# A change to a kernel

A Trainium2 kernel in raw Bass. Each change is traced through the code before it is run; then its result is given, and at the end why.

## The inputs

From the reference program:

~~~python
D_MODEL = 1024
BATCH = 1
SEQ = 1024
DEPTH = 1
GRID_W = 64
CTX_LEN = 256
MLA_HEADS = 8
QK_NOPE = 64
QK_ROPE = 32
V_HEAD = 64
Q_LORA = 384
KV_LORA = 256
Q_BLOCK = 128
ROPE_THETA = 10000.0
MLA_SCALE = (QK_NOPE + QK_ROPE) ** -0.5
M_HEADS = 4
M_DQK = 64
M_DV = 128
CHUNK = 128
N_EXPERTS = 32
TOP_K = 4
D_FF = 1024
SWIGLU_LIMIT = 7.0
SWIGLU_ALPHA = 1.702
MOE_BLOCK = 128
EPS = 1e-6
MLA_WIDTH = MLA_HEADS * V_HEAD
MLSTM_WIDTH = M_HEADS * M_DV
MIX_WIDTH = MLA_WIDTH + MLSTM_WIDTH
IN_SPLITS = (Q_LORA, KV_LORA, QK_ROPE, M_HEADS * M_DQK, M_HEADS * M_DQK, MLSTM_WIDTH, MLSTM_WIDTH, 4 * M_HEADS)
IN_WIDTH = sum(IN_SPLITS)
kernel_name = "hybrid_mla_mlstm_moe_dit_block"
_drawn_inputs = setup_inputs
def setup_inputs(seed: int = 0) -> dict:
    key = jax.random.key(seed)
    ks = jax.random.split(key, 24)
    L, D = DEPTH, D_MODEL
    nrm = lambda k, shape, scale: jax.random.normal(k, shape, jnp.float32) * scale
    gain = lambda k, shape: 1.0 + nrm(k, shape, 0.05)
    b_gates = (nrm(ks[9], (L, 4, M_HEADS), 0.3) + jnp.array([0.0, 3.0, 0.0, 3.0], jnp.float32)[None, :, None]).reshape(L, 4 * M_HEADS)
    return {
        "x": nrm(ks[0], (BATCH, SEQ, D), 1.0),
        "c": nrm(ks[1], (BATCH, D), 1.0),
        "ctx": nrm(ks[2], (BATCH, CTX_LEN, D), 1.0),
        "c_ctx": nrm(ks[3], (D,), 1.0),
        "w_mod": nrm(ks[4], (L, D, 6 * D), D ** -0.5),
        "b_mod": nrm(ks[5], (L, 6 * D), 0.01),
        "norm1_g": gain(ks[6], (L, D)),
        "w_in": nrm(ks[7], (L, D, IN_WIDTH), D ** -0.5),
        "b_gates": b_gates,
        "q_norm_g": gain(ks[8], (L, Q_LORA)),
        "w_uq": nrm(ks[10], (L, Q_LORA, MLA_HEADS * (QK_NOPE + QK_ROPE)), Q_LORA ** -0.5),
        "kv_norm_g": gain(ks[11], (L, KV_LORA)),
        "w_ukv": nrm(ks[12], (L, KV_LORA, MLA_HEADS * (QK_NOPE + V_HEAD)), KV_LORA ** -0.5),
        "m_norm_g": gain(ks[13], (L, MLSTM_WIDTH)),
        "w_out": nrm(ks[14], (L, MIX_WIDTH, D), MIX_WIDTH ** -0.5),
        "norm2_g": gain(ks[15], (L, D)),
        "router_w": nrm(ks[16], (L, D, N_EXPERTS), D ** -0.5),
        "router_b": nrm(ks[17], (L, N_EXPERTS), 0.01),
        "w_gu": nrm(ks[18], (L, N_EXPERTS, D, 2 * D_FF), D ** -0.5),
        "b_gu": nrm(ks[19], (L, N_EXPERTS, 2 * D_FF), 0.01),
        "w_down": nrm(ks[20], (L, N_EXPERTS, D_FF, D), D_FF ** -0.5),
        "b_down": nrm(ks[21], (L, N_EXPERTS, D), 0.01),
        "final_norm_g": gain(ks[22], (D,)),
    }
def setup_inputs(seed=0):
    import zlib
    import numpy as np
    out = dict(_drawn_inputs(seed))
    spreads = {}
    factors = {'q_norm_g': 6.347, 'router_b': 3.201, 'b_gu': 8.0, 'b_down': 8.0}
    for name, (base, spread) in spreads.items():
        noise = np.random.default_rng([zlib.crc32(name.encode()), seed]).standard_normal(out[name].shape)
        drawn = base * np.exp(spread * noise) if base else spread * noise
        out[name] = __import__('jax').numpy.asarray(drawn.astype(out[name].dtype))
    for name, factor in factors.items():
        out[name] = (out[name] * factor).astype(out[name].dtype)
    return out
~~~

## The kernel

This version passes the check below. Parts that the changes do not touch are left out, as marked.

~~~python
from collections import namedtuple
from contextlib import contextmanager
import numpy as np
import concourse.bass as bass
from concourse import mybir
F32 = mybir.dt.float32
F32R = mybir.dt.float32r
BF16 = mybir.dt.bfloat16
I32 = mybir.dt.int32
U32 = mybir.dt.uint32
ALU = mybir.AluOpType
ACT = mybir.ActivationFunctionType
AX = mybir.AxisListType
P = 128
D = 1024
KD = D // P
# ... lines 17 to 23 left out
QL, KVL, NOPE, ROPE, VH, HEADS = 384, 256, 64, 32, 64, 8
MH, MQK, MV = 4, 64, 128
NE, TOPK, FF = 32, 4, 1024
# ... lines 27 to 60 left out
    def at(self, name, shape, dt, offset):
        return self.nc.alloc_sbuf_tensor_at(name, shape, dt, offset=offset)
# ... lines 63 to 70 left out
    WIDE = 2 * D
    with semaphores(nc, "modulation") as sem:
        s_rows, s_id = sem("c_rows_in"), sem("ident_ready")
        s_cd, s_ct, s_exp = sem("mod_chain_dve"), sem("c_cols_ready"), sem("exp_ready")
# ... lines 75 to 198 left out
        s_ca, s_cd = sem("proj_chain_act"), sem("proj_chain_dve")
# ... lines 200 to 589 left out
                def columns(pair):
                    dve.wait_ge(s_qc, pair + 1)
                    src = PS[:, G0:G0 + 3, :].rearrange("p b (x d r) -> p (b x) d r", d=2, r=32)
                    for q in range(2):
                        for d in range(2):
                            ins = dve.tensor_copy(m.qcol[:, 2 * pair + q, :, 4 * d:4 * d + 4], src[:, q * NT:(q + 1) * NT, d, 0:MH])
                    if pair:
                        ins = dve.tensor_copy(m.dcol[:, :, :], PS[:, G0 + 2, 256:256 + 4 * NT].rearrange("p (c t) -> p c t", c=4))
                    ins.then_inc(s_qcd, 1)
# ... lines 599 to 792 left out
        s_cd = sem("mlstm_chain_dve")
        s_msk, s_e, s_kw, s_qw = sem("gate_rows_masked"), sem("weights_ready"), sem("k_weighted"), sem("scaled_q_ready")
        s_st, s_pt, s_u, s_num = sem("scores_done"), sem("weighted_scores_ready"), sem("kv_products_done"), sem("numerators_done")
        s_c, s_h, s_pre = sem("state_updated"), sem("h_written"), sem("attention_inputs_in")
        (m.hsum,), end = m.run(m.W, [("hsum", [P, TX, MH * MV], F32)])
        (ptt0, ptt1, ewt0, ewt1, qw0, qw1, other, small), end = m.run(end, [
            ("ptt0", [P, MH, P], F32), ("ptt1", [P, MH, P], F32), ("ewt0", [P, MH, P], F32), ("ewt1", [P, MH, P], F32),
            ("qw0", [P, 2, P], F32), ("qw1", [P, 2, P], F32), ("other", [P, MH * MV], F32), ("small", [P, 3, MH], F32)])
# ... lines 801 to 810 left out
        EARLY = [(wq0[:, :, 0:NOPE + ROPE], uq[:, :, 0, :]), (wk0[:, :, :], ukv[:, :, 0, 0:NOPE]),
                 (wv[:, 0, :, :], ukv[:, 0, :, NOPE:]), (wv[:, 1, :, :], ukv[:, 1, :, NOPE:]),
                 (cst_tab[NOPE:NOPE + ROPE, :], a["cs_tabT"]), (cst_tab[96:128, :], a["sn_tabT"]),
                 (wq1[:, :, 0:NOPE + ROPE], uq[:, :, 1, :]), (wk1[:, :, :], ukv[:, :, 1, 0:NOPE])]
# ... lines 815 to 933 left out
def phase_attention(nc, a, m, PS):
    DQ = NOPE + ROPE
    NQ = SEQ // P
    HALF = SEQ // 2
    NST = 2 * NT
    S0, T0, O0, R0 = 0, 3, 6, 7
    HQ = NQ // 2
    AUG = DQ + HQ
# ... lines 942 to 950 left out
        s_gv, s_gl, s_gr, s_gc = sem("mlstm_square_sums"), sem("mlstm_log"), sem("mlstm_rstd_raw"), sem("mlstm_gate_chain")
# ... lines 952 to 1335 left out
def phase_output(nc, a, m, PS):
    with semaphores(nc, "output") as sem:
        s_pad, s_bi, s_bp = sem("padding_rows_stored"), sem("expert_biases_in"), sem("expert_bias_parts")
        s_x = [sem("x_in0"), sem("x_in1")]
        s_cd, s_sel = sem("out_chain_dve"), sem("group_selector_ready")
# ... lines 1341 to 1356 left out
        (selg, part), end = m.run(m.out_early_end, [("selg", [P, NE], F32), ("part", [P, P], F32)])
# ... lines 1358 to 1368 left out
        (m.bias3, m.logits), end = m.run(BIAS_AT, [("bias3", [96, 2 * FF], BF16), ("logits", [P, TX, NE], F32)])
# ... lines 1370 to 1380 left out
        with nc.Block() as block:
# ... lines 1382 to 1539 left out
            def _(pe):
# ... lines 1541 to 1595 left out
                        h2_transposes(t - 1, 1 - j)
                logit_parts(TX - 2)
                logits(TX - 2)
# ... lines 1599 to 1604 stand in the diff
NWIDE0 = N192 + 2
N32 = NWIDE0 + 3
C_ONE, NS = 3 * NPAIR, 30
NBLK = C_ONE + NX + NS
GRID_W = 256
G_CAP, G_COL, G_VISIT, G_KEY = 139, 140, 141, 144
BIAS_AT = 197536
TABLES_AT = BIAS_AT + 4 * FF
# ... lines 1613 to 1619 stand in the diff
    narrow = [(64, 3 * p + 2, 2 * p + 1) for p in [*range(N192, NWIDE0), *range(N32, NPAIR)]]
    least = [(32, 3 * p + 2, 2 * p + 1) for p in range(NWIDE0, N32)]
    for r, place in enumerate(wide + mixed + alone + full + narrow + least + [(192, 0, 0)]):
# ... lines 1623 to 1638 left out
def phase_route(nc, a, m, PS):
    TK = TX * TOPK
    with semaphores(nc, "route") as sem:
        s_cd = sem("route_chain_dve")
# ... lines 1643 to 1647 left out
        s_cs, s_tp = sem("column_selectors_ready"), sem("token_pairs_ready")
# ... lines 1649 to 1664 left out
        more, end = m.run(end, [
            ("rowsel", [P, TK, P], F32), ("colsel", [P, TK, NBLK], F32), ("pairs", [P, TK, 2, NBLK], F32),
            ("b1d", [NE, NE], F32), ("b1c", [NE, 1], F32), ("cmpT", [NE, NS], F32), ("nbi", [P, NE], I32), ("ohg", [P, TK, NE], F32),
            ("blk", [P, NE + NS], F32), ("tokf", [P, NBLK], F32), ("empty", [P, NBLK], F32),
            ("zeros", [P, NE], F32), ("key", [P, NE], F32), ("above", [P, NE, NE], F32), ("place", [P, NE], F32),
            ("plan", [NE, 2, NE], F32), ("expm", [NE, NE], F32), ("expr", [NE, 1], F32), ("visitm", [NE, NE], F32),
# ... lines 1671 to 1679 left out
        (m.tokens, m.gates, m.table, m.esel), m.free = m.run(TABLES_AT, [
            ("tokens", [P, NBLK], I32), ("gates", [P, NBLK], F32), ("table", [P, NE + NS + 1], I32), ("esel", [96, NE + NS], BF16)])
# ... lines 1682 to 1688 left out
        with nc.Block() as block:
# ... lines 1690 to 1772 left out
            def _(dve):
# ... lines 1774 to 1850 left out
                second = slice(1, C_ONE, 3)
                chain.done(dve.scalar_tensor_tensor(out=tokf[:, second], in0=empty[:, second], scalar=float(P), in1=tokf[:, second],
# ... lines 1853 to 1859 stand in the diff
FULL = (Part(0, 0, (6, 7), (0, 1), (4, 5), 6, 7),)
# ... lines 1861 to 1868 stand in the diff
    ALPHA = 1.702
    DN = 4
    with semaphores(nc, "experts") as sem:
        s_w = m.s_w
        s_hi, s_lo, s_used, s_gb = sem("chunk_hi_ready"), sem("chunk_lo_ready"), sem("chunks_used"), sem("g2_rows_in")
        s_xg, s_sc = sem("rows_gathered"), sem("rows_added")
        s_step, s_yf, s_pc, s_cd = sem("indirect_dma_may_start"), sem("y_free"), sem("index_copied"), sem("linear_clamped")
        s_sel, s_g, s_sg, s_gc = sem("selector_ready"), sem("gate_clamped"), sem("silu_ready"), sem("gate_column_ready")
        s_h, s_tp, s_eh, s_el = sem("hidden_ready"), sem("transposed"), sem("transpose_hi_kept"), sem("transpose_kept")
        s_bias, s_y = sem("selector_used"), sem("y_ready")
# ... lines 1879 to 1882 left out
        x_at = end
# ... lines 1884 to 1887 left out
        xTr = [m.at(f"xTr{p}", [P, KD, P // 2], F32, x_at + 4096 * p) for p in range(2)]
        (hTh0, hTh1, hTl0, hTl1), end = m.run(HIDDEN_AT, [
            ("hTh0", [P, KD, P], F32R), ("hTh1", [P, KD, P], F32R), ("hTl0", [P, KD, P], F32R), ("hTl1", [P, KD, P], F32R)])
# ... lines 1891 to 1898 stand in the diff
        xg, y, hid = m.xg, (y0, y1), (hid0, hid1)
        xTh, xTl, hTh, hTl = (xTh0, xTh1), (xTl0, xTl1), (hTh0, hTh1), (hTl0, hTl1)
        idxg, idxs, gcol = (idxg0, idxg1), (idxs0, idxs1), (gcol0, gcol1)
# ... lines 1902 to 1906 left out
        rows = m.at("rows", [P, TX, D], F32, W0 + 5 * 8192)
# ... lines 1908 to 1922 left out
        whv, wlv, wrv = ([s.rearrange("p (k g n) -> p k g n", k=2, g=2) for s in ws] for ws in (wh, wl, w))
# ... lines 1924 to 1929 left out
            return v * n + n
        def turned(bank):
# ... lines 1932 to 1937 stand in the diff
        def tile_cols(part, u):
            n = D // part.tiles
            return slice(n * u, n * u + n)
        with nc.Block() as block:
            @block.sync
            def _(sp):
                sp.dma_start(g2bc[:, :], a["mod"][0:1, M_G2:M_G2 + D].to_broadcast([P, D])).then_inc(s_gb, 16)
# ... lines 1945 to 1999 left out
            def _(pool):
                n1 = last_block(pool)
                def gather(col, parts, read, copied):
                    pool.wait_ge(s_tp, read)
                    for p in range(parts):
                        pool.tensor_copy(idxg[p][:, :], m.tokens[:, bass.ds(col + p, 1)]).then_inc(s_pc, 1)
                    pool.wait_ge(s_pc, copied)
                    for p in range(parts):
                        pool.sem_inc(s_step, 1)
                        pool.indirect_dma_start(out=xg[p][:, :], out_offset=None, in_=a["h2"],
                                                in_offset=bass.IndirectOffsetOnAxis(ap=idxg[p][:, 0:1], axis=0)).then_inc(s_xg, 16)
                def scatter(col, rows_of, v, copied, done, chunks_of_next=0):
                    for p in range(len(rows_of)):
                        pool.tensor_copy(idxs[p][:, :], m.tokens[:, bass.ds(col + p, 1)]).then_inc(s_pc, 1)
                    pool.wait_ge(s_pc, copied)
                    pool.wait_ge(s_y, v + 2)
                    if chunks_of_next:
                        pool.wait_ge(s_used, (v + 1) * NW + chunks_of_next)
                    for p, n in enumerate(rows_of):
                        pool.sem_inc(s_step, 1)
                        pool.indirect_dma_start(out=a["acc"], out_offset=bass.IndirectOffsetOnAxis(ap=idxs[p][0:n, 0:1], axis=0),
# ... lines 2021 to 2051 stand in the diff
                for t in range(TX):
                    col = slice(t, t + 1)
                    pool.wait_ge(s_v, t + 1)
# ... lines 2055 to 2058 left out
                    pool.tensor_tensor(rs[:, col], rs[:, col], rt[:, col], ALU.mult).then_inc(s_rn, 1)
            @block.tensor
            def _(pe):
                n1 = last_block(pe)
                def turn_rows(banks, half):
                    for p, bank in enumerate(banks[half]):
                        for q in range(4):
                            k = 4 * half + q
                            ins = pe.transpose(PS[:, bank, q * P:(q + 1) * P], xg[p][:, k * P:(k + 1) * P], m.ident[:, :])
                    ins.then_inc(s_tp, 1)
# ... lines 2069 to 2077 left out
                def bias(part, j):
                    b = part.second if j else part.first
                    if part.tiles:
                        both = m.bias3.rearrange("r (g n) -> r g n", g=2)
                        n = H // part.tiles
                        for u in range(part.tiles):
                            mm = pe.matmul(PS[tile_rows(part, u), b[0], 0:2 * n], sel[:, 0:P // part.tiles], both[:, :, H * j + n * u:H * j + n * u + n],
# ... lines 2085 to 2091 stand in the diff
                    end = c % 4 == 3 and kk == 1
                    if part.tiles:
                        n = H // part.tiles
# ... lines 2095 to 2159 left out
                def visit(v, split, parts, following, rows_in, y_before=4):
# ... lines 2161 to 2165 left out
                    for c in range(NW):
# ... lines 2167 to 2198 left out
                        if c == (9 if raw else 8) and not alone:
                            pe.wait_ge(s_h, 2 * v + 2)
# ... lines 2201 to 2203 left out
                            continue
                        if c == 9 and following:
                            pe.wait_ge(s_xg, rows_in)
# ... lines 2207 to 2224 stand in the diff
                def down_biases(t):
                    s = 2 * (t % 4)
                    if t >= 4:
# ... lines 2228 to 2252 left out
            def _(act):
                n1 = last_block(act)
                def rows_kept(half, parts, banks, which):
                    act.wait_ge(s_tp, which)
                    for part in sorted(parts, key=lambda part: not part.tiles):
                        p, ks = part.n, slice(4 * half, 4 * half + 4)
                        if part.tiles:
# ... lines 2260 to 2265 stand in the diff
                        p, bank, ks = part.n, part.upper if half else part.lower, slice(4 * half, 4 * half + 4)
                        if part.tiles:
                            act.activation(hTr[p][:, ks, 0:P // part.tiles], folded(bank, part.tiles), ACT.Copy, scale=1.0 / ALPHA).then_inc(s_eh, 1)
                        else:
                            act.activation(hTh[p][:, ks, :], turned(bank), ACT.Copy, scale=1.0 / ALPHA).then_inc(s_eh, 1)
                def split(c, v, used, by=s_used):
                    act.wait_ge(s_w[c], landed(v, c))
                    if used is not None:
                        act.wait_ge(by, used)
                    act.activation(wh[c % SLOTS][:, :], w[c][:, :], ACT.Copy).then_inc(s_hi, 1)
# ... lines 2276 to 2280 left out
                def silus(parts, j, before):
                    for p, part in enumerate(parts):
                        n = H // part.tiles if part.tiles else H
                        act.wait_ge(s_g, before + (len(parts) * j + p + 1))
                        act.activation(hid[p][:, 0:n], hid[p][:, 0:n], ACT.Silu).then_inc(s_sg, 1)
                def bias_parts():
                    act.wait_ge(s_bd, 48)
# ... lines 2288 to 2294 stand in the diff
                        else:
                            split(c, v, v * NW + (c - SLOTS + 1))
                    def ahead(c):
                        if next_split and nth is not None:
                            split(c, v + 1, nth * NW + (NW + c - SLOTS + 1), s_parts)
                        elif next_split:
                            split(c, v + 1, v * NW + (NW + c - SLOTS + 1))
                    this(3)
                    this(4)
                    this(5)
# ... lines 2305 to 2348 stand in the diff
                    act.wait_ge(s_y, NV + n1 + (g + 2))
                    act.activation(yh[:, cols], y0[:, cols], ACT.Copy).then_inc(s_yh, 1)
                def squares(t):
                    act.wait_ge(s_sum, t + 1)
                    act.activation(sqj[:, :], rows[:, t, :], ACT.Square, accum_out=ss[:, t:t + 1]).then_inc(s_ss, 1)
# ... lines 2354 to 2365 left out
            def _(dve):
                n1 = last_block(dve)
                def turn_kept(dst, half, parts, banks, which, scale=1.0):
                    hi, lo = dst
                    raw = sum(part.tiles > 0 for part in parts)
                    for part in parts:
                        p, ks = part.n, slice(4 * half, 4 * half + 4)
                        if not part.tiles:
                            dve.wait_ge(s_eh, which + (raw + p + 1))
# ... lines 2375 to 2385 stand in the diff
                split(1, 2)
                split(2, 3)
                dve.sem_inc(s_y, 1)
# ... lines 2389 to 2420 left out
                def columns(parts, v, col):
                    for part in parts:
                        p = part.n
                        if part.tiles:
                            for u in range(part.tiles):
                                ins = dve.tensor_copy(gcol[p][tile_rows(part, u), :], m.gates[tile_rows(part, 0), bass.ds(col + p, 1)])
                        else:
                            ins = dve.tensor_copy(gcol[p][:, :], m.gates[:, bass.ds(col + p, 1)])
# ... lines 2429 to 2435 stand in the diff
                    dve.wait_ge(s_gc, v + 1)
                    for part in parts:
                        p, b = part.n, part.down
                        if part.tiles:
                            for u in range(part.tiles):
                                up, cols = tile_rows(part, u), tile_cols(part, u)
                                ins = dve.scalar_tensor_tensor(out=y[p][tile_rows(part, 0), cols], in0=PS[up, b[0], 0:D // part.tiles], scalar=gcol[p][up, :],
                                                               in1=g2bc[up, cols], op0=ALU.mult, op1=ALU.mult)
                        else:
# ... lines 2445 to 2451 stand in the diff
                        if next_split:
                            split(c, n_split * NW + (NW + c + 1))
# ... lines 2454 to 2474 left out
                    if next_split:
                        turn_kept(xT, 0, following, banks[0], n_eh + 2 * n)
                        ahead(0)
                        turn_kept(xT, 1, following, banks[1], n_eh + (2 * n + len(following)))
# ... lines 2479 to 2492 stand in the diff
                    columns(parts, v, col)
                    selector(v)
                    keep_hidden(0, parts[0].lower)
                    clamped(parts, 1, v, before, None)
# ... lines 2497 to 2505 stand in the diff
                    else:
# ... lines 2507 to 2530 stand in the diff
                dve.tensor_tensor(bparts[NE:2 * NE, :], braw[NE:2 * NE, :], bparts[NE:2 * NE, :].bitcast(F32), ALU.subtract).then_inc(s_bk, 1)
                dve.wait_ge(s_gk, 1)
                dve.tensor_tensor(gparts[2 * NE:, :, :], graw[2 * NE:, :, :], gparts[2 * NE:, :, :].bitcast(F32), ALU.subtract).then_inc(s_gk, 1)
# ... lines 2534 to 2536 left out
                dve.wait_ge(s_used, (n1 + NV) * NW + NW)
# ... lines 2538 to 2565 left out
def build_program(nc, a, last=9):
# ... lines 2567 to 2574 left out
    (m.ident, m.cols, m.s1x, m.s1c, m.csilu, m.eps, m.bgates, m.cs_tab, m.sn_tab), end = m.run(SB0, [
        ("ident", [P, P], F32), ("cols", [P, N_COLS], F32), ("s1x", [P, KD], F32), ("s1c", [P, KD], F32),
        ("csilu", [P, KD, 32], F32), ("eps", [P, 1], F32), ("bgates", [P, 16], F32),
        ("cs_tab", [P, NT, ROPE], F32), ("sn_tab", [P, NT, ROPE], F32)])
# ... lines 2579 to 2589 left out
    with nc.psum_tensor("PS", [P, 8, 512], F32) as PS:
# ... lines 2591 to 2597 left out
    row, col = (t // 64).astype(np.float32), (t % 64).astype(np.float32)
    pairs = ROPE // 4
# ... lines 2600 to 2638 left out
~~~

## The check

Each version is built for the chip and then run in the instruction-level simulator with its race detector on. The run must end, and the outputs must be finite and agree with the reference within bounds. A version can fail by a data race, a semaphore race, a deadlock, NaN or inf, wrong values, a read of memory that it has not written, or a refusal by the build. The simulator fills memory that was never written with NaN and refuses most reads of bytes that still belong to an earlier tile.

## Change 1, to the kernel above

~~~diff
--- before.py
+++ after.py
@@ -1599,6 +1599,9 @@
                 h2_transposes(TX - 1, 1)
                 logit_parts(TX - 1)
                 logits(TX - 1)
+Part = namedtuple("Part", "n tiles first second down lower upper")
+Moving = namedtuple("Moving", "rows parts")
+EARLY, LATE = (Moving(rows, (Part(0, 0, (0, 2), (4, 6), (0, 1), None, None), Part(1, 0, (1, 3), (5, 7), (2, 3), None, None))) for rows in (240, 212))
 NW = 12
 NPAIR, NBIG, NX = 14, 8, 4
 N192, NV = NPAIR - NBIG, 2 * NPAIR
@@ -1613,7 +1616,7 @@
 HIDDEN_AT = 204416
 def visit_plan():
     cap, col, visit = np.zeros(NE), np.zeros(NE), np.zeros(NE)
-    wide = [(256, 3 * p, 2 * p) for p in range(NWIDE0, NPAIR)]
+    wide = [((EARLY if p < N32 else LATE).rows, 3 * p, 2 * p) for p in range(NWIDE0, NPAIR)]
     mixed = [(192 if p + 1 < NWIDE0 else 160, 3 * p, 2 * p) for p in range(1, NWIDE0)]
     alone = [(128, C_ONE + x, NV + x) for x in range(NX)]
     full = [(128, 3 * p + 2, 2 * p + 1) for p in range(N192)]
@@ -1853,7 +1856,6 @@
                                                     op0=ALU.mult, op1=ALU.add))
                 dve.tensor_scalar(m.tokens[:, :], tokf[:, :], -1.0, None, ALU.add).then_inc(s_tok, 1)
                 chain.done(dve.tensor_copy(m.gates[:, :], PS[:, 2, NBLK:2 * NBLK]))
-Part = namedtuple("Part", "n tiles first second down lower upper")
 WIDE = (Part(0, 0, (0, 1), (4, 5), (0, 1), 0, 6), Part(1, 0, (2, 3), (6, 7), (2, 3), 1, 7))
 MIXED = (Part(0, 0, (0, 1), (4, 5), (0, 1), 0, 6), Part(1, 2, (2,), (6,), (2,), 1, 7))
 SHORT = (Part(0, 0, (0, 1), (4, 5), (0, 1), 0, 6), Part(1, 4, (2,), (6,), (2,), 1, 7))
@@ -1861,8 +1863,11 @@
 NARROW = (Part(0, 2, (6,), (0,), (4,), 6, 7),)
 LEAST = (Part(0, 4, (6,), (5,), (4,), 6, 7),)
 SPILL = (Part(0, 0, (0, 1), (2, 3), (4, 5), 6, 7),)
-FOR_BIG, FOR_SMALL, FOR_SPILL = ((0, 1), (2, 3)), ((4,), (5,)), ((6,), (7,))
+FOR_BIG, FOR_MOVING, FOR_SMALL, FOR_SPILL = ((0, 1), (2, 3)), ((0, 1), (5, 6)), ((4,), (5,)), ((6,), (7,))
 N_SPLIT = 2 * N192 + NBIG
+def turns_before(i):
+    return 6 * i + (2 * NWIDE0 + 2)
+TURNS_PAIRED = turns_before(NPAIR)
 def phase_experts(nc, a, m, PS):
     H = FF // 2
     SLOTS = 3
@@ -1891,8 +1896,12 @@
         hTr = [m.at(f"hTr{p}", [P, KD, P // 2], F32, HIDDEN_AT + 4096 * p) for p in range(2)]
         lin = [m.at(f"lin{p}", [P, H], F32, HIDDEN_AT + 8192 + 4096 * p + 2048) for p in range(2)]
         g2bc = m.at("g2bc", [P, D], F32, end + 4096)
+        xTm = m.at("xTm", [P, KD, 2, 2 * P], F32R, x_at)
+        hidm = m.at("hidm", [P, 2, 2, 2 * P], F32, x_at + 16384)
+        hTm = m.at("hTm", [P, KD, 2, 2 * P], F32R, HIDDEN_AT)
+        linm = m.at("linm", [P, 2, 2, 2 * P], F32, HIDDEN_AT + 8192)
         (sel, idxg0, idxg1, idxs0, idxs1, gcol0, gcol1, epsf), end = m.run(m.free, [
-            ("sel", [96, P], BF16), ("idxg0", [P, 1], I32), ("idxg1", [P, 1], I32), ("idxs0", [P, 1], I32), ("idxs1", [P, 1], I32),
+            ("sel", [96, 2 * P], BF16), ("idxg0", [P, 1], I32), ("idxg1", [P, 1], I32), ("idxs0", [P, 1], I32), ("idxs1", [P, 1], I32),
             ("gcol0", [P, 1], F32), ("gcol1", [P, 1], F32), ("epsf", [P, 1], F32)])
         assert end <= HIDDEN_AT
         y0 = m.at("y0", [P, D], F32, SB0 + 512)
@@ -1932,6 +1941,10 @@
             return PS[:, bank, :].rearrange("p (q n) -> p q n", q=4)
         def folded(bank, tiles):
             return PS[:, bank, 0:4 * P // tiles].rearrange("p (q n) -> p q n", q=4)
+        def pair(bank, n):
+            return PS[:, bank, :].rearrange("p (b n) -> p b n", b=2)[:, :, 0:n]
+        def token_cols(p, rows):
+            return slice(P * p, min(P * p + P, rows))
         def tile_rows(part, u):
             n = P // part.tiles
             return slice(n * u, n * u + n)
@@ -2021,31 +2034,31 @@
                                                 in_=y[p][0:n, :], in_offset=None, compute_op=ALU.add).then_inc(s_sc, 16)
                     pool.wait_ge(s_sc, done)
                     pool.sem_inc(s_yf, 1)
-                def big(i, second, chunks_of_next=0):
-                    gather(3 * i + 3, 2, 8 * i + 6, 6 * i + 3)
+                def big(i, second, turns, chunks_of_next=0):
+                    gather(3 * i + 3, 2, turns, 6 * i + 3)
                     scatter(3 * i, (P, second), 2 * i, 6 * i + 5, 48 * i + 32, chunks_of_next)
-                def small(i, n):
-                    gather(3 * i + 5, 1, 8 * i + 10, 6 * i + 6)
+                def small(i, n, turns):
+                    gather(3 * i + 5, 1, turns, 6 * i + 6)
                     scatter(3 * i + 2, (n,), 2 * i + 1, 6 * i + 7, 48 * i + 48)
                 pool.memset(epsf[:, :], EPS).then_inc(s_ep, 1)
                 pool.sem_inc(s_yf, 1)
                 gather(2, 1, 2, 1)
                 with pool.Fori(0, N192) as i:
-                    big(i, P // 2)
-                    small(i, P)
+                    big(i, P // 2, 8 * i + 6)
+                    small(i, P, 8 * i + 10)
                 for i in range(N192, NWIDE0):
-                    big(i, P // 2 if i + 1 < NWIDE0 else P // 4)
-                    small(i, P // 2)
+                    big(i, P // 2 if i + 1 < NWIDE0 else P // 4, 8 * i + 6)
+                    small(i, P // 2, 8 * i + 10)
                 with pool.Fori(NWIDE0, N32) as i:
-                    big(i, P, chunks_of_next=9)
-                    small(i, P // 4)
+                    big(i, EARLY.rows - P, 6 * i + (2 * NWIDE0 + 4), chunks_of_next=9)
+                    small(i, P // 4, 6 * i + (2 * NWIDE0 + 8))
                 with pool.Fori(N32, NPAIR - 1) as i:
-                    big(i, P)
-                    small(i, P // 2)
-                big(NPAIR - 1, P)
+                    big(i, LATE.rows - P, 6 * i + (2 * NWIDE0 + 4))
+                    small(i, P // 2, 6 * i + (2 * NWIDE0 + 8))
+                big(NPAIR - 1, LATE.rows - P, 6 * (NPAIR - 1) + (2 * NWIDE0 + 4))
                 scatter(C_ONE - 1, (P // 2,), NV - 1, 6 * NPAIR, 48 * NPAIR)
                 with pool.Fori(0, n1) as i:
-                    gather(i + (C_ONE + 1), 1, 4 * i + (4 * NV + 2), 2 * i + (6 * NPAIR + 1))
+                    gather(i + (C_ONE + 1), 1, 4 * i + TURNS_PAIRED, 2 * i + (6 * NPAIR + 1))
                     scatter(i + C_ONE, (P,), i + NV, 2 * i + (6 * NPAIR + 2), 16 * i + (48 * NPAIR + 16))
                 pool.sem_inc(s_added, 1)
                 newton = Chain(pool, s_nw)
@@ -2085,7 +2098,7 @@
                                            start=True, stop=False)
                     else:
                         for g in range(2):
-                            mm = pe.matmul(PS[:, b[g], :], sel[:, :], m.bias3[:, FF * g + H * j:FF * g + H * j + H], start=True, stop=False)
+                            mm = pe.matmul(PS[:, b[g], :], sel[:, 0:P], m.bias3[:, FF * g + H * j:FF * g + H * j + H], start=True, stop=False)
                     return mm
                 def gate_up(part, c, kk):
                     b, k, s = part.second if c >= 4 else part.first, 2 * (c % 4) + kk, c % SLOTS
@@ -2207,18 +2220,76 @@
                             turn_rows(following, 0)
                         if c == 10 and following and parts is not LEAST:
                             turn_rows(following, 1)
+                def moving(v, split, how, rows_in):
+                    n = how.rows
+                    def block(j, g, b):
+                        part = how.parts[b // 2]
+                        bank, at = (part.second if j else part.first)[g], 2 * P * (b % 2)
+                        return PS[:, bank, at:at + n]
+                    def biases(j):
+                        for g in range(2):
+                            for b in range(4):
+                                at = FF * g + H * j + P * b
+                                mm = pe.matmul(block(j, g, b), m.bias3[:, at:at + P], sel[:, 0:n], start=b % 2 == 0, stop=False, skip_group_check=True)
+                        return mm
+                    def gate_up_blocks(c, kk):
+                        j, k, s = c // 4, 2 * (c % 4) + kk, c % SLOTS
+                        for b in range(4):
+                            for g in range(2):
+                                out = block(j, g, b)
+                                pe.matmul(out.unsqueeze(1).to_broadcast([P, 2, n]), whv[s][:, kk, g, P * b:P * b + P], xTm[:, k, :, 0:n], start=False, stop=False, skip_group_check=True)
+                                mm = pe.matmul(out, wlv[s][:, kk, g, P * b:P * b + P], xTm[:, k, 0, 0:n], start=False, stop=k == KD - 1, skip_group_check=True)
+                        return mm
+                    def down_tile(part, c, kk):
+                        k, s = 2 * (c - 8) + kk, c % SLOTS
+                        cols = token_cols(part.n, n)
+                        for x, ws in ((0, whv), (0, wlv), (1, whv)):
+                            for g in range(2):
+                                mm = pe.matmul(PS[0:cols.stop - cols.start, part.down[g], :], hTm[:, k, x, cols], ws[s][:, kk, g, :],
+                                               start=k == 0 and x == 0 and ws is whv, stop=k == KD - 1 and x == 1)
+                        return mm
+                    pe.wait_ge(s_sel, v + 1)
+                    pe.wait_ge(s_el, 4 * v + 1)
+                    biases(0)
+                    for c in range(NW):
+                        pe.wait_ge(s_lo, split * NW + (c + 1))
+                        if c == 2:
+                            pe.wait_ge(s_el, 4 * v + 2)
+                        if c == 4:
+                            pe.wait_ge(s_y, v + 1)
+                            biases(1).then_inc(s_bias, 1)
+                        if c == 8:
+                            pe.wait_ge(s_el, 4 * v + 3)
+                        if c == 10:
+                            pe.wait_ge(s_el, 4 * v + 4)
+                        if c < 8:
+                            for kk in range(2):
+                                mm = gate_up_blocks(c, kk)
+                        else:
+                            for part in (how.parts if c % 2 == 0 else how.parts[::-1]):
+                                for kk in range(2):
+                                    mm = down_tile(part, c, kk)
+                        mm.then_inc(s_used, 1)
+                        if c == 9:
+                            pe.wait_ge(s_h, 2 * v + 2)
+                            pe.wait_ge(s_xg, rows_in)
+                            turn_rows(FOR_SMALL, 0)
+                        if c == 10:
+                            turn_rows(FOR_SMALL, 1)
                 with pe.Fori(0, N192) as i:
                     mixed(2 * i, i, 2 * i, 48 * i + 16)
                     visit(2 * i + 1, 2 * i + 1, FULL, FOR_BIG, 48 * i + 48)
                 for i in range(N192, NWIDE0):
                     mixed(2 * i, i, i + N192, 48 * i + 16, MIXED if i + 1 < NWIDE0 else SHORT)
-                    visit(2 * i + 1, None, NARROW, FOR_BIG, 48 * i + 48)
+                    visit(2 * i + 1, None, NARROW, FOR_BIG if i + 1 < NWIDE0 else FOR_MOVING, 48 * i + 48)
                 with pe.Fori(NWIDE0, N32) as i:
-                    visit(2 * i, i + N192, WIDE, FOR_SMALL, 48 * i + 16)
-                    visit(2 * i + 1, None, LEAST, FOR_BIG, 48 * i + 48)
-                with pe.Fori(N32, NPAIR) as i:
-                    visit(2 * i, i + N192, WIDE, FOR_SMALL, 48 * i + 16)
-                    visit(2 * i + 1, None, NARROW, FOR_BIG, 48 * i + 48)
+                    moving(2 * i, i + N192, EARLY, 48 * i + 16)
+                    visit(2 * i + 1, None, LEAST, FOR_MOVING, 48 * i + 48)
+                with pe.Fori(N32, NPAIR - 1) as i:
+                    moving(2 * i, i + N192, LATE, 48 * i + 16)
+                    visit(2 * i + 1, None, NARROW, FOR_MOVING, 48 * i + 48)
+                moving(2 * NPAIR - 2, NPAIR - 1 + N192, LATE, 48 * NPAIR - 32)
+                visit(NV - 1, None, NARROW, FOR_BIG, 48 * NPAIR)
                 with pe.Fori(0, n1) as i:
                     visit(i + NV, i + N_SPLIT, SPILL, FOR_SPILL, 16 * i + (48 * NPAIR + 16), y_before=8)
                 visit(n1 + NV, n1 + N_SPLIT, SPILL, None, None, y_before=8)
@@ -2260,6 +2331,11 @@
                             act.activation(xTr[p][:, ks, :], turned(banks[p])[:, :, 0:64], ACT.Copy).then_inc(s_eh, 1)
                         else:
                             act.activation(xTh[p][:, ks, :], turned(banks[p]), ACT.Copy).then_inc(s_eh, 1)
+                def moving_rows_kept(half, how, which):
+                    act.wait_ge(s_tp, which)
+                    for part in how.parts:
+                        cols, ks = token_cols(part.n, how.rows), slice(4 * half, 4 * half + 4)
+                        act.activation(xTm[:, ks, 0, cols], turned(FOR_MOVING[half][part.n])[:, :, 0:cols.stop - cols.start], ACT.Copy).then_inc(s_eh, 1)
                 def hidden_kept(half, parts, which):
                     act.wait_ge(s_tp, which)
                     for part in sorted(parts, key=lambda part: not part.tiles):
@@ -2288,7 +2364,7 @@
                     act.activation(bparts[:, :], braw[:, :], ACT.Copy).then_inc(s_bk, 1)
                     act.wait_ge(s_gd, 48)
                     act.activation(gparts[:, :, :], graw[:, :, :], ACT.Copy).then_inc(s_gk, 1)
-                def visit(v, parts, before, following, banks, next_split, last=False, nth=None):
+                def visit(v, parts, before, following, banks, next_split, turns, last=False, nth=None):
                     def this(c):
                         if nth is not None:
                             split(c, v, nth * NW + (c - SLOTS + 1), s_parts)
@@ -2305,44 +2381,79 @@
                     this(6)
                     silus(parts, 0, before)
                     this(7)
-                    hidden_kept(0, parts, 4 * v + 3)
+                    hidden_kept(0, parts, turns + 1)
                     this(8)
                     this(9)
                     this(10)
                     silus(parts, 1, before)
-                    hidden_kept(1, parts, 4 * v + 4)
+                    hidden_kept(1, parts, turns + 2)
                     this(11)
                     if last:
                         bias_parts()
                     if following and next_split:
-                        rows_kept(0, following, banks[0], 4 * v + 5)
+                        rows_kept(0, following, banks[0], turns + 3)
                         ahead(0)
-                        rows_kept(1, following, banks[1], 4 * v + 6)
+                        rows_kept(1, following, banks[1], turns + 4)
                         ahead(1)
                         ahead(2)
-                def narrow(v, parts, before, following=WIDE):
+                def moving(v, how, before):
+                    n = how.rows
+                    def this(c):
+                        split(c, v, v * NW + (c - SLOTS + 1))
+                    def silus(j):
+                        for p in range(2):
+                            act.wait_ge(s_g, before + (2 * j + p + 1))
+                            act.activation(hidm[:, p, :, 0:n], hidm[:, p, :, 0:n], ACT.Silu).then_inc(s_sg, 1)
+                    def hidden_parts(j):
+                        act.wait_ge(s_h, 2 * v + (j + 1))
+                        for p in range(2):
+                            k = 4 * j + 2 * p
+                            act.activation(hTm[:, k:k + 2, 0, 0:n], hidm[:, p, :, 0:n], ACT.Copy, scale=1.0 / ALPHA).then_inc(s_eh, 1)
+                    this(3)
+                    this(4)
+                    this(5)
+                    this(6)
+                    silus(0)
+                    this(7)
+                    hidden_parts(0)
+                    this(8)
+                    this(9)
+                    this(10)
+                    silus(1)
+                    hidden_parts(1)
+                    this(11)
+                def narrow(v, parts, before, following, turns):
+                    def rows(half, which):
+                        if following in (EARLY, LATE):
+                            moving_rows_kept(half, following, which)
+                        else:
+                            rows_kept(half, following, FOR_BIG[half], which)
                     silus(parts, 0, before)
                     silus(parts, 1, before)
                     split(0, v + 1, None)
-                    rows_kept(0, following, FOR_BIG[0], 4 * v + (4 if parts is LEAST else 5))
+                    rows(0, turns + (2 if parts is LEAST else 3))
                     split(1, v + 1, None)
-                    rows_kept(1, following, FOR_BIG[1], 4 * v + 6)
+                    rows(1, turns + 4)
                     split(2, v + 1, None)
                 with act.Fori(0, N192) as i:
-                    visit(2 * i, MIXED, 6 * i, FULL, FOR_SMALL, True, nth=i)
-                    visit(2 * i + 1, FULL, 6 * i + 4, MIXED, FOR_BIG, True)
+                    visit(2 * i, MIXED, 6 * i, FULL, FOR_SMALL, True, 8 * i + 2, nth=i)
+                    visit(2 * i + 1, FULL, 6 * i + 4, MIXED, FOR_BIG, True, 8 * i + 6)
                 for i in range(N192, NWIDE0):
-                    visit(2 * i, MIXED if i + 1 < NWIDE0 else SHORT, 6 * i, None, None, False, nth=i)
-                    narrow(2 * i + 1, NARROW, 6 * i + 4, MIXED if i + 1 < NWIDE0 else WIDE)
-                with act.Fori(NWIDE0, N32) as i:
-                    visit(2 * i, WIDE, 6 * i, None, None, False)
-                    narrow(2 * i + 1, LEAST, 6 * i + 4)
-                with act.Fori(N32, NPAIR) as i:
-                    visit(2 * i, WIDE, 6 * i, None, None, False)
-                    narrow(2 * i + 1, NARROW, 6 * i + 4)
+                    visit(2 * i, MIXED if i + 1 < NWIDE0 else SHORT, 6 * i, None, None, False, 8 * i + 2, nth=i)
+                    narrow(2 * i + 1, NARROW, 6 * i + 4, MIXED if i + 1 < NWIDE0 else EARLY, 8 * i + 6)
+                with act.Fori(NWIDE0, N32 - 1) as i:
+                    moving(2 * i, EARLY, 6 * i)
+                    narrow(2 * i + 1, LEAST, 6 * i + 4, EARLY, 6 * i + (2 * NWIDE0 + 4))
+                moving(2 * N32 - 2, EARLY, 6 * (N32 - 1))
+                narrow(2 * N32 - 1, LEAST, 6 * (N32 - 1) + 4, LATE, 6 * (N32 - 1) + (2 * NWIDE0 + 4))
+                with act.Fori(N32, NPAIR - 1) as i:
+                    moving(2 * i, LATE, 6 * i)
+                    narrow(2 * i + 1, NARROW, 6 * i + 4, LATE, 6 * i + (2 * NWIDE0 + 4))
+                moving(2 * NPAIR - 2, LATE, 6 * (NPAIR - 1))
+                narrow(NV - 1, NARROW, 6 * (NPAIR - 1) + 4, WIDE, 6 * (NPAIR - 1) + (2 * NWIDE0 + 4))
                 with act.Fori(0, n1) as i:
-                    visit(i + NV, SPILL, 2 * i + 6 * NPAIR, SPILL, FOR_SPILL, True)
-                visit(n1 + NV, SPILL, 2 * n1 + 6 * NPAIR, None, None, False, last=True)
+                    visit(i + NV, SPILL, 2 * i + 6 * NPAIR, SPILL, FOR_SPILL, True, 4 * i + TURNS_PAIRED)
+                visit(n1 + NV, SPILL, 2 * n1 + 6 * NPAIR, None, None, False, 4 * n1 + TURNS_PAIRED, last=True)
                 act.preload_act_table_set("natural_log_exp_and_others")
                 for g in range(2):
                     cols = slice(512 * g, 512 * g + 512)
@@ -2375,11 +2486,18 @@
                             ins = dve.scalar_tensor_tensor(out=lo[p][:, ks, :], in0=turned(banks[p]), scalar=scale, in1=hi[p][:, ks, :].bitcast(F32),
                                                            op0=ALU.mult, op1=ALU.subtract)
                     ins.then_inc(s_el, 1)
+                def moving_rows_low(half, how, which):
+                    for part in how.parts:
+                        cols, ks = token_cols(part.n, how.rows), slice(4 * half, 4 * half + 4)
+                        dve.wait_ge(s_eh, which + (part.n + 1))
+                        ins = dve.tensor_tensor(xTm[:, ks, 1, cols], turned(FOR_MOVING[half][part.n])[:, :, 0:cols.stop - cols.start],
+                                                xTm[:, ks, 0, cols].bitcast(F32), ALU.subtract)
+                    ins.then_inc(s_el, 1)
                 def split(c, done):
                     dve.wait_ge(s_hi, done)
                     dve.tensor_tensor(wl[c % SLOTS][:, :], w[c][:, :], wh[c % SLOTS][:, :].bitcast(F32), ALU.subtract).then_inc(s_lo, 1)
                 xT, hT = (xTh, xTl), (hTh, hTl)
-                dve.tensor_copy(sel[:, :], m.esel[:, 0:1].to_broadcast([96, P])).then_inc(s_sel, 1)
+                dve.tensor_copy(sel[:, :], m.esel[:, 0:1].to_broadcast([96, 2 * P])).then_inc(s_sel, 1)
                 split(0, 1)
                 turn_kept(xT, 0, MIXED, FOR_BIG[0], 0)
                 turn_kept(xT, 1, MIXED, FOR_BIG[1], 2)
@@ -2429,7 +2547,7 @@
                     ins.then_inc(s_gc, 1)
                 def selector(v):
                     dve.wait_ge(s_bias, v + 1)
-                    dve.tensor_copy(sel[:, :], m.esel[:, bass.ds(v + 1, 1)].to_broadcast([96, P])).then_inc(s_sel, 1)
+                    dve.tensor_copy(sel[:, :], m.esel[:, bass.ds(v + 1, 1)].to_broadcast([96, 2 * P])).then_inc(s_sel, 1)
                 def result(parts, v):
                     dve.wait_ge(s_used, v * NW + NW)
                     dve.wait_ge(s_yf, v + 1)
@@ -2445,7 +2563,7 @@
                             ins = dve.scalar_tensor_tensor(out=y[p].rearrange("p (g n) -> p g n", g=2), in0=PS[:, b[0]:b[0] + 2, :], scalar=gcol[p][:, :],
                                                            in1=g2bc.rearrange("p (g n) -> p g n", g=2), op0=ALU.mult, op1=ALU.mult)
                     ins.then_inc(s_y, 1)
-                def visit(v, col, parts, before, n_split, n_eh, following, banks, next_split, last=False, nth=None):
+                def visit(v, col, parts, before, n_split, n_eh, following, banks, next_split, turns, last=False, nth=None):
                     def this(c):
                         split(c, n_split * NW + (c + 1))
                     def ahead(c):
@@ -2479,14 +2597,74 @@
                         ahead(1)
                     else:
                         for half in range(2):
-                            dve.wait_ge(s_tp, 4 * v + (5 + half))
-                            dve.tensor_copy(xTr[0][:, 4 * half:4 * half + 4, :], turned(banks[half][0])[:, :, 0:64]).then_inc(s_el, 1)
+                            raw_rows_kept(half, banks, turns + (3 + half))
                     result(parts, v)
                     ahead(2)
-                def narrow(v, parts, col, before, n_split, n_eh, following=WIDE):
+                def raw_rows_kept(half, banks, which):
+                    dve.wait_ge(s_tp, which)
+                    dve.tensor_copy(xTr[0][:, 4 * half:4 * half + 4, :], turned(banks[half][0])[:, :, 0:64]).then_inc(s_el, 1)
+                def moving(v, col, how, before, n_split, n_eh, turns):
+                    n = how.rows
+                    def clamps(j):
+                        dve.wait_ge(s_used, v * NW + (4 * j + 4))
+                        for part in how.parts:
+                            dve.tensor_scalar(hidm[:, part.n, :, 0:n], pair((part.second if j else part.first)[0], n), 7.0, ALPHA, ALU.min, ALU.mult).then_inc(s_g, 1)
+                        for part in how.parts:
+                            dve.tensor_scalar(linm[:, part.n, :, 0:n], pair((part.second if j else part.first)[1], n), 7.0, -7.0, ALU.min, ALU.max).then_inc(s_cd, 1)
+                    def products(j):
+                        for p in range(2):
+                            dve.wait_ge(s_cd, before + (2 * j + p + 1))
+                            dve.wait_ge(s_sg, before + (2 * j + p + 1))
+                            ins = dve.scalar_tensor_tensor(out=hidm[:, p, :, 0:n], in0=linm[:, p, :, 0:n], scalar=1.0, in1=hidm[:, p, :, 0:n], op0=ALU.add, op1=ALU.mult)
+                        ins.then_inc(s_h, 1)
+                    def hidden_low(j):
+                        for p in range(2):
+                            k = 4 * j + 2 * p
+                            dve.wait_ge(s_eh, n_eh + (2 * j + p + 1))
+                            ins = dve.scalar_tensor_tensor(out=hTm[:, k:k + 2, 1, 0:n], in0=hidm[:, p, :, 0:n], scalar=1.0 / ALPHA, in1=hTm[:, k:k + 2, 0, 0:n].bitcast(F32),
+                                                           op0=ALU.mult, op1=ALU.subtract)
+                        ins.then_inc(s_el, 1)
+                    def results():
+                        dve.wait_ge(s_used, v * NW + NW)
+                        dve.wait_ge(s_yf, v + 1)
+                        dve.wait_ge(s_gc, v + 1)
+                        for part in how.parts:
+                            p, b = part.n, part.down
+                            up = slice(0, min(P, n - P * p))
+                            ins = dve.scalar_tensor_tensor(out=y[p][up, :].rearrange("p (g n) -> p g n", g=2), in0=PS[up, b[0]:b[0] + 2, :], scalar=gcol[p][up, :],
+                                                           in1=g2bc[up, :].rearrange("p (g n) -> p g n", g=2), op0=ALU.mult, op1=ALU.mult)
+                        ins.then_inc(s_y, 1)
+                    def this(c):
+                        split(c, n_split * NW + (c + 1))
+                    this(3)
+                    this(4)
+                    this(5)
+                    clamps(0)
+                    this(6)
+                    products(0)
+                    this(7)
+                    hidden_low(0)
+                    this(8)
+                    this(9)
+                    clamps(1)
+                    products(1)
+                    columns(how.parts, v, col)
+                    selector(v)
+                    this(10)
+                    hidden_low(1)
+                    this(11)
+                    for half in range(2):
+                        raw_rows_kept(half, FOR_SMALL, turns + (1 + half))
+                    results()
+                def narrow(v, parts, col, before, n_split, n_eh, following, turns):
                     tiles = parts[0].tiles
+                    def rows(half, which):
+                        if following in (EARLY, LATE):
+                            moving_rows_low(half, following, which)
+                        else:
+                            turn_kept(xT, half, following, FOR_BIG[half], which)
                     def keep_hidden(half, bank):
-                        dve.wait_ge(s_tp, 4 * v + (3 + (2 * half if parts is LEAST else half)))
+                        dve.wait_ge(s_tp, turns + (1 + (2 * half if parts is LEAST else half)))
                         dve.tensor_scalar(hTr[0][:, 4 * half:4 * half + 4, 0:P // tiles], folded(bank, tiles), 1.0 / ALPHA, None, ALU.mult).then_inc(s_el, 1)
                     clamped(parts, 0, v, before, None)
                     hidden(parts, 0, before)
@@ -2497,9 +2675,9 @@
                     hidden(parts, 1, before)
                     keep_hidden(1, parts[0].upper)
                     split(0, n_split * NW + 1)
-                    turn_kept(xT, 0, following, FOR_BIG[0], n_eh)
+                    rows(0, n_eh)
                     split(1, n_split * NW + 2)
-                    turn_kept(xT, 1, following, FOR_BIG[1], n_eh + 2)
+                    rows(1, n_eh + 2)
                     if parts is LEAST:
                         split(2, n_split * NW + 3)
                         result(parts, v)
@@ -2507,24 +2685,26 @@
                         result(parts, v)
                         split(2, n_split * NW + 3)
                 with dve.Fori(0, N192) as i:
-                    visit(2 * i, 3 * i, MIXED, 6 * i, 2 * i, 12 * i + 4, FULL, FOR_SMALL, True, nth=i)
-                    visit(2 * i + 1, 3 * i + 2, FULL, 6 * i + 4, 2 * i + 1, 12 * i + 10, MIXED, FOR_BIG, True)
+                    visit(2 * i, 3 * i, MIXED, 6 * i, 2 * i, 12 * i + 4, FULL, FOR_SMALL, True, 8 * i + 2, nth=i)
+                    visit(2 * i + 1, 3 * i + 2, FULL, 6 * i + 4, 2 * i + 1, 12 * i + 10, MIXED, FOR_BIG, True, 8 * i + 6)
                 for i in range(N192, NWIDE0):
                     eh = 8 * i + 4 * N192
-                    visit(2 * i, 3 * i, MIXED if i + 1 < NWIDE0 else SHORT, 6 * i, i + N192, eh + 4, None, FOR_SMALL, False, nth=i)
-                    narrow(2 * i + 1, NARROW, 3 * i + 2, 6 * i + 4, i + (N192 + 1), eh + 8, MIXED if i + 1 < NWIDE0 else WIDE)
-                with dve.Fori(NWIDE0, N32) as i:
-                    eh = 8 * i + 4 * N192
-                    visit(2 * i, 3 * i, WIDE, 6 * i, i + N192, eh + 4, None, FOR_SMALL, False)
-                    narrow(2 * i + 1, LEAST, 3 * i + 2, 6 * i + 4, i + (N192 + 1), eh + 8)
-                with dve.Fori(N32, NPAIR) as i:
-                    eh = 8 * i + 4 * N192
-                    visit(2 * i, 3 * i, WIDE, 6 * i, i + N192, eh + 4, None, FOR_SMALL, False)
-                    narrow(2 * i + 1, NARROW, 3 * i + 2, 6 * i + 4, i + (N192 + 1), eh + 8)
+                    visit(2 * i, 3 * i, MIXED if i + 1 < NWIDE0 else SHORT, 6 * i, i + N192, eh + 4, None, FOR_SMALL, False, 8 * i + 2, nth=i)
+                    narrow(2 * i + 1, NARROW, 3 * i + 2, 6 * i + 4, i + (N192 + 1), eh + 8, MIXED if i + 1 < NWIDE0 else EARLY, 8 * i + 6)
+                def moving_pair(i, how, small, following):
+                    eh, turns = 8 * i + 4 * N192, 6 * i + (2 * NWIDE0 + 2)
+                    moving(2 * i, 3 * i, how, 6 * i, i + N192, eh + 4, turns)
+                    narrow(2 * i + 1, small, 3 * i + 2, 6 * i + 4, i + (N192 + 1), eh + 8, following, turns + 2)
+                with dve.Fori(NWIDE0, N32 - 1) as i:
+                    moving_pair(i, EARLY, LEAST, EARLY)
+                moving_pair(N32 - 1, EARLY, LEAST, LATE)
+                with dve.Fori(N32, NPAIR - 1) as i:
+                    moving_pair(i, LATE, NARROW, LATE)
+                moving_pair(NPAIR - 1, LATE, NARROW, WIDE)
                 E0 = 12 * N192 + 8 * NBIG
                 with dve.Fori(0, n1) as i:
-                    visit(i + NV, i + C_ONE, SPILL, 2 * i + 6 * NPAIR, i + N_SPLIT, 4 * i + (E0 + 4), SPILL, FOR_SPILL, True)
-                visit(n1 + NV, n1 + C_ONE, SPILL, 2 * n1 + 6 * NPAIR, n1 + N_SPLIT, 4 * n1 + (E0 + 4), None, None, False, last=True)
+                    visit(i + NV, i + C_ONE, SPILL, 2 * i + 6 * NPAIR, i + N_SPLIT, 4 * i + (E0 + 4), SPILL, FOR_SPILL, True, 4 * i + TURNS_PAIRED)
+                visit(n1 + NV, n1 + C_ONE, SPILL, 2 * n1 + 6 * NPAIR, n1 + N_SPLIT, 4 * n1 + (E0 + 4), None, None, False, 4 * n1 + TURNS_PAIRED, last=True)
                 dve.wait_ge(s_lo, (n1 + N_SPLIT) * NW + NW)
                 dve.tensor_copy(tokl[:, :], m.tokens[:, bass.ds(n1 + C_ONE, 1)]).then_inc(s_oh, 1)
                 dve.wait_ge(s_bk, 1)
~~~

### Trace

1. Hunks in order.
- `Part` moves up. New `Moving`, `EARLY` (rows 240), `LATE` (rows 212), with first banks (0,2)/(1,3), second (4,6)/(5,7), down (0,1)/(2,3).
- `visit_plan`: wide cap goes from 256 to 240 or 212.
- `FOR_MOVING` = banks (0,1) then (5,6); `turns_before`, `TURNS_PAIRED`.
- SBUF: `xTm`, `hidm`, `hTm`, `linm` over old regions; `sel` doubles to [96, 256].
- Helpers `pair`, `token_cols`.
- Pool: the s_tp values become parameters, and the second scatter takes 112 or 84 rows.
- PE: `bias` slices `sel[:, 0:P]`; `moving` replaces the WIDE visits.
- ACT and DVE: `moving`, the row keepers, `turns` arguments, loops with the last trips peeled.

2. Names. NPAIR=14, N192=6, NWIDE0=8, N32=11. `EARLY` in the mLSTM phase is assigned inside that function, so it is local there and the module name survives. `following in (EARLY, LATE)` compares tuples; WIDE and MIXED compare unequal at their first element.

3. s_tp. Two turns come before visit 0, then four per ordinary visit, so pair 8 starts at 66. `moving` makes no hidden transposes, only `turn_rows(FOR_SMALL, 0)` and `(…, 1)`: 2, and the narrow visit 4. Before pair i the count is 66+6(i-8) = 6i+18, matching `6 * i + (2 * NWIDE0 + 2)`. For i=8, Pool's big gather waits 68 and the small one 72; for i=13, big waits 98. After the pairs: 102 = `TURNS_PAIRED`. ACT narrow at i=8 uses turns 68: LEAST turns lower 69, rows0 70, upper 71, rows1 72; `rows(0, turns + 2)`, `rows(1, turns + 4)` and `1 + 2 * half` agree.

4. s_eh, s_el, s_g, s_cd. Rows give 2+2 and `hidden_parts` 2+2, so s_eh gains 8 per pair; at i=8, eh=88, rows 89-92, hidden 93-96, and DVE waits `n_eh + (2*j+p+1)` = 93..96. Next rows use eh+8=96, then 98. s_el: rows are 4v+1 and 4v+2, `hidden_low` 4v+3 and 4v+4, as PE waits. s_g and s_cd: four in `moving`, two in narrow, `before` = 6i. s_y, s_gc, s_sel and s_bias rise by one per visit, s_h by two. Rows-in: 48*14-32 = 640 = 48*13+16. Every count fits.

5. Can the engines block each other in `moving`? DVE does chunks 3,4,5, then `clamps(0)` on used 4; PE gets there with lo 4. ACT `this(6)` needs used 4, then silu on s_g, which DVE raises before its `this(6)`. ACT `this(7)` needs used 5; PE's c=4 waits `s_y, v+1`, raised by the previous result, earlier on DVE. PE c=8 waits `hidden_low(0)`, before DVE's 8. `clamps(1)` needs used 8; ACT's 8, 9, 10 need used 6, 7, 8. `this(11)` needs used 9. PE c=10 needs `hidden_low(1)`, whose inputs precede it, and DVE's row waits come after. Pool's chunks_of_next=9 waits on a narrow chunk that needs no later scatter. No cycle.

6. PSUM at the entry. Does `biases(0)` hit a live bank? It writes 0-3 after s_el 4v+1, so row half 0 (banks 0,1) is read by both engines; from pair 9 on, banks 2,3 last held the earlier moving results, covered by s_y in the narrow visit. Row half 1 is now in 5,6, read before c=2 passes. `biases(1)` writes 4-7: 4 is covered by s_y v+1, 5 and 6 by s_el 4v+2, and 7 by the narrow upper copy.

7. PSUM inside. Down writes 0-3 after s_el 4v+3, hence after `clamps(0)`. Small turns in 4 and 5 follow `s_h, 2v+2`, after `clamps(1)` read 4-7. In a following LEAST, first=6 is free; second=5 is written at c=4, after the raw copy that c=2 is expected to await; the body of `visit` there is left out. FOR_MOVING half 1 in 5,6 comes after LEAST's second and lower copies, as s_h 2v+2 implies. ACT and DVE row copies alternate banks under s_eh.

8. `has_written`. Blocks b=0 and b=1 share a bank at columns 0 and 256. `start=b % 2 == 0` clears the bank and overwrites 0:n; b=1 finds clear bits and overwrites. The Trainium skill's PSUM page names this idiom, first_mm only on the first matmul with disjoint columns. Later matmuls all use start False. Down: start holds once per bank (k=0, x=0, whv), and 112 or 84 output rows match the DVE read `up`.

9. Operands. Bias: lhsT `bias3[:, at:at+P]`, rhs `sel[:, 0:n]`, both bf16 on 96 partitions, giving bias down the partitions, as the transposed layout wants. Gate/up: lhsT 128 columns, moving 2n = 480 or 424, at most 512. The output is `out.unsqueeze(1).to_broadcast([P, 2, n])`, a zero step, so hi and lo parts land on the same columns of one instruction. Does each pass add? The PSUM page says a flagless matmul adds where the bit is set, element by element, and all bits were set by the bias. The Trainium skill does not say how repeated addresses in one output behave; whether the passing `gate_up` has the form is left out. This is the main open risk: if only the last write survived, the hi product would be lost.

10. Layout of hidden. Block b is FF row 128b of half j; `pair` gives [p, b%2], stored at k = 4j+2p, so k = 4j+b, and down uses k = 2(c-8)+kk. The clamp by ALPHA, Silu, 1/ALPHA and lin+1 are the same formula.

11. SBUF overlaps. `xTm` is 16384 bytes, as four 4096 tiles; `hidm` follows with 4096; whether another live tile lies there is in left-out lines. `hTm` ends at 220800. `linm` lies at +8192..12288, over hTm k=4,5. `products(1)` reads linm, s_h follows, then ACT writes k=4..7: ordered. `clamps(1)` overwrites `hidm` after ACT's copies (s_eh) and after `hidden_low(0)` on the same engine. Raw rows land on `xTm` after s_tp, raised past c=8, when PE no longer reads xTm. ACT's next `xTm` rows follow PE turns made after the narrow gate/up. Columns 240..255 are never read.

12. Space: tables start at 197536+4096 = 201632; NBLK=76, so 304+304+252+124 = 984 gives 202616. `sel` 512 plus 28 gives 203156, and 203392 with 32-byte rounding, below 204416.

13. Routing. Smaller caps push more to spill. Four experts at 1024: 784 over 240 and 812 over 212 both need 7 blocks, 28 in all, and five or more over cap give at most about 28; NS is 30. Caps 240 and 212 are exact numbers; the plan lines are left out, but 160 and 192 already pass through them. Scatter rows 112 and 84 equal the rows `results` writes.

14. Weighing. Counts, banks and aliases close, but for the points that steps 7 and 11 leave to left-out lines. The riskiest new access is the zero-step PSUM output; its bits are set by `biases`, which supports two additions, though support for the repeated address is unproven; failure there would be wrong values. The forecast is a pass.

Verdict before the run: it passes the check (chance of passing: 72 in 100).

### Result

The version was refused by the build.

~~~text
AssertionError: Matmult output 0 (PS): the access pattern [[4096, 128], [0, 2], [1, 240]] ([step, count] pairs, steps in elements) names some elements more than once. No semaphore wait can go between two writes of one instruction, and bass does not define which of them stays (an accumulating DMA loses additions). Name each element once, or split the instruction into several, each waiting for the one before to complete.
  line 2073, in phase_experts: @block.tensor
  line 2286, in _: moving(2 * i, i + N192, EARLY, 48 * i + 16)
  line 2267, in moving: mm = gate_up_blocks(c, kk)
  line 2240, in gate_up_blocks: pe.matmul(out.unsqueeze(1).to_broadcast([P, 2, n]), whv[s][:, kk, g, P * b:P * b + P], xTm[:, k, :, 0:n], start=False, stop=False, skip_group_check=True)
~~~

## Trying a fix

Step 9 already found it: the pattern [[4096, 128], [0, 2], [1, 240]] is `out.unsqueeze(1).to_broadcast([P, 2, n])` with n = 240 from `EARLY`; its step 0, count 2 is refused. `LATE` shares the line. One matmul per half of `xTm` names each element once.

~~~diff
--- before.py
+++ after.py
@@ -2238,5 +2238,6 @@
                             for g in range(2):
                                 out = block(j, g, b)
-                                pe.matmul(out.unsqueeze(1).to_broadcast([P, 2, n]), whv[s][:, kk, g, P * b:P * b + P], xTm[:, k, :, 0:n], start=False, stop=False, skip_group_check=True)
+                                for x in range(2):
+                                    pe.matmul(out, whv[s][:, kk, g, P * b:P * b + P], xTm[:, k, x, 0:n], start=False, stop=False, skip_group_check=True)
                                 mm = pe.matmul(out, wlv[s][:, kk, g, P * b:P * b + P], xTm[:, k, 0, 0:n], start=False, stop=k == KD - 1, skip_group_check=True)
                         return mm
~~~

Each output is now a plain [128, 240] or [128, 212] block, and the bits set by `biases` make both products add, in queue order. The semaphore increment stays on the last matmul of a chunk, so no count moves, and no space is added. What remains is a fault the early refusal hid: `hidm` over a left-out tile, the shared banks of blocks b = 0 and 1, or spill capacity at caps 240 and 212. A pass is likelier than not. Chance of passing: 76 in 100.

The patched version failed with a data race.

~~~text
RaceCondition: Single-core race (core 0)
WRITE(hidm_8923) without proper synchronization with prior op READ(hidm_8923) which is DVE instruction #1428, but this WRITE is only synchronized with DVE instructions through #1427.
Prior Instruction I-16117 : DVE TensorScalarPtr wait:S[experts_transpose_hi_kept]>=R[DVE_tmp_16114] out=[dt.float32r@hTm_8924_set+256:[[4096, 128], [512, 2], [1, 240]]] in=[dt.float32@hidm_8923_set:[[1024, 128], [256, 2], [1, 240]], 0.5875440658049353, dt.float32@hTm_8924_set:[[4096, 128], [512, 2], [1, 240]]] op0=AluOpType.mult reverse0=False op1=AluOpType.subtract reverse1=False apply_transpose=False is_tensor_scalar_addr=False is_scalar_tensor_tensor=True is_tensor_tensor_scan=False negate_second_output=False 
[cut]
~~~

### A second try, on top of the first

The run shows that the first fault is gone and another that it hid now shows. The prior read, DVE #1428, writes hTm at +256 and reads `hidm` from its start: `hidden_low(0)`, p = 0. The message is cut before it prints the writer. By the code that is the DVE's own `clamps(1)`, whose first instruction overwrites `hidm` half 0. Its wait for `s_used` at v * NW + 8 counts chunk 7, which PE runs after the `s_lo` of `this(7)`; that split is #1427, directly before the read. `this(8)` and `this(9)` wait for `s_hi` only, and nothing orders #1428. `hidden_low(0)` raises `s_el` to 4 * v + 3 on its last instruction, so a wait for that count before `clamps(1)` supplies the order for both halves. `hidden_low(1)` is already covered by the later PE chunks.

~~~diff
--- before.py
+++ after.py
@@ -2648,4 +2648,5 @@
                     this(8)
                     this(9)
+                    dve.wait_ge(s_el, 4 * v + 3)
                     clamps(1)
                     products(1)
~~~

The wait counts two `s_el` increments of the rows and the one of `hidden_low(0)`, all earlier on the DVE, so it cannot block, and the next increment follows it. It adds no count and no space. `linm` is already ordered through `s_h` and `s_eh`. The run stopped at a race inside `moving`, so the later reuses of `xTm`, the later narrow visits, the later row moves into banks 5 and 6 and the final values stay untested. Chance of passing: 72 in 100.

The patched version passed the check.

The run confirms the two edits together, in the simulator; the patched version was not run on a chip. The split cures the refusal. The wait clears the race report on `hidm`; no run tested it without the split. The change's layout, caps and counts stay. What is given up is the one instruction for the high and low rows, and the freedom to start `clamps(1)` before `hidden_low(0)` completes. None of the three faults that the first try named as remaining showed: the next fault was the DVE's own reuse of `hidm` inside `moving`.

## Why change 1 failed

The rule of the refusal belongs to bass: one instruction must not name an output element more than once, whatever the bits in PSUM allow between instructions. With plain `out`, the bits set by `biases` make each matmul add.

The race has its own rule: the detector wants a wait that covers the read, or an explicit drain, between a DVE read and a later DVE write of the same bytes. Before the change `turn_kept` read the hidden rows from PSUM, so a low part did not read `hid` on the DVE.

On a chip. The build refuses this version, so no program exists and nothing reaches a chip.

The trace in hindsight. Step 9 found the exact line and its zero step, called it "the main open risk", and let it through. It leaned on all bits being set by the bias, and step 14 took that as support for two additions. The PSUM page's element-by-element rule describes a flagless matmul's add or overwrite; it does not license one output pattern that names an address twice. Step 9 also considered only wrong values as the failure, not a refusal. Step 14 then forecast a pass with the point open.

Step 11 closed the overwrite of `hidm` by `clamps(1)` with "after `hidden_low(0)` on the same engine". That is issue order used as completion order. The detector objected as soon as the build went through, and the patched version supplies the order with a wait on `s_el`.

To carry over. When a matmul is merged by giving its output a broadcast dimension, write out the output's [step, count] pairs: bass refuses a destination pattern that names an element more than once, as a step of 0 with a count above 1 does, even if every PSUM bit is set for accumulation.
